# A change to a kernel

A Trainium2 kernel in raw Bass. Each change is traced through the code before it is run; then its result is given, and at the end why.

## The inputs

From the reference program:

~~~python
D_MODEL = 1024
BATCH = 1
SEQ = 256
DEPTH = 2
HEAD_DIM = 64
V_DIM = 2 * HEAD_DIM
ATTN_W = D_MODEL // 2
N_HEADS = ATTN_W // V_DIM
QK_W = N_HEADS * 2 * HEAD_DIM
CONV_W = D_MODEL // 2
CONV_K = 3
N_CONV_GROUPS = 8
D_FF = (((8 * D_MODEL) // 3 + 255) // 256) * 256
NUM_BUCKETS = 32
MAX_EXACT = NUM_BUCKETS // 2
MAX_DISTANCE = 128
Q_BLOCK = 128
NORM_EPS = 1e-6
SUBLN_EPS = 1e-5
COL_SIZES = (QK_W, QK_W, ATTN_W, CONV_W, CONV_W, CONV_W, D_MODEL, D_MODEL)
IN_COLS = sum(COL_SIZES)
kernel_name = "hybrid_diffattn_shortconv_macaron"
_drawn_inputs = setup_inputs
def setup_inputs(seed: int = 0) -> dict:
    key = jax.random.key(seed)
    ks = jax.random.split(key, 24)
    nrm = lambda k, shape, fan_in, s=1.0: jax.random.normal(k, shape, jnp.float32) * (s * fan_in ** -0.5)
    gain = lambda k, shape: 1.0 + 0.05 * jax.random.normal(k, shape, jnp.float32)
    return {
        "x": jax.random.normal(ks[0], (BATCH, SEQ, D_MODEL), jnp.float32),
        "norm_ffn1_g": gain(ks[1], (DEPTH, D_MODEL)),
        "ffn1_w_gate": nrm(ks[2], (DEPTH, D_MODEL, D_FF), D_MODEL),
        "ffn1_w_up": nrm(ks[3], (DEPTH, D_MODEL, D_FF), D_MODEL),
        "ffn1_w_down": nrm(ks[4], (DEPTH, D_FF, D_MODEL), D_FF),
        "norm_mix_g": gain(ks[5], (DEPTH, D_MODEL)),
        "w_in": nrm(ks[6], (DEPTH, D_MODEL, IN_COLS), D_MODEL),
        "lambda_q1": 0.1 * jax.random.normal(ks[7], (DEPTH, HEAD_DIM), jnp.float32),
        "lambda_k1": 0.1 * jax.random.normal(ks[8], (DEPTH, HEAD_DIM), jnp.float32),
        "lambda_q2": 0.1 * jax.random.normal(ks[9], (DEPTH, HEAD_DIM), jnp.float32),
        "lambda_k2": 0.1 * jax.random.normal(ks[10], (DEPTH, HEAD_DIM), jnp.float32),
        "subln_g": gain(ks[11], (DEPTH, V_DIM)),
        "rel_bias": 0.5 * jax.random.normal(ks[12], (NUM_BUCKETS, N_HEADS), jnp.float32),
        "conv_w": nrm(ks[13], (DEPTH, CONV_K, CONV_W), CONV_K),
        "w_branch_attn": nrm(ks[14], (DEPTH, ATTN_W, D_MODEL), ATTN_W),
        "w_branch_conv": nrm(ks[15], (DEPTH, CONV_W, D_MODEL), CONV_W),
        "w_out": nrm(ks[16], (DEPTH, D_MODEL, D_MODEL), D_MODEL),
        "norm_ffn2_g": gain(ks[17], (DEPTH, D_MODEL)),
        "ffn2_w_gate": nrm(ks[18], (DEPTH, D_MODEL, D_FF), D_MODEL),
        "ffn2_w_up": nrm(ks[19], (DEPTH, D_MODEL, D_FF), D_MODEL),
        "ffn2_w_down": nrm(ks[20], (DEPTH, D_FF, D_MODEL), D_FF),
        "final_g": gain(ks[21], (D_MODEL,)),
    }
def setup_inputs(seed=0):
    import zlib
    import numpy as np
    out = dict(_drawn_inputs(seed))
    spreads = {}
    factors = {'lambda_q2': 5.733}
    for name, (base, spread) in spreads.items():
        noise = np.random.default_rng([zlib.crc32(name.encode()), seed]).standard_normal(out[name].shape)
        drawn = base * np.exp(spread * noise) if base else spread * noise
        out[name] = __import__('jax').numpy.asarray(drawn.astype(out[name].dtype))
    for name, factor in factors.items():
        out[name] = (out[name] * factor).astype(out[name].dtype)
    return out
~~~

## The kernel

This version passes the check below. Parts that the changes do not touch are left out, as marked.

~~~python
import math
from contextlib import ExitStack, contextmanager
import numpy as np
import concourse.bass as bass
from concourse import mybir
F32 = mybir.dt.float32
F32R = mybir.dt.float32r
ACT = mybir.ActivationFunctionType
ALU = mybir.AluOpType
AX = mybir.AxisListType
P = 128
D_MODEL, SEQ, DEPTH = 1024, 256, 2
HEAD_DIM = 64
V_DIM = 2 * HEAD_DIM
ATTN_W = D_MODEL // 2
N_HEADS = ATTN_W // V_DIM
QK_W = N_HEADS * 2 * HEAD_DIM
CONV_W = D_MODEL // 2
CONV_K = 3
D_FF = (((8 * D_MODEL) // 3 + 255) // 256) * 256
NUM_BUCKETS = 32
MAX_EXACT = NUM_BUCKETS // 2
MAX_DISTANCE = 128
NORM_EPS = 1e-6
SUBLN_EPS = 1e-5
MASKED = -1.0e30
KT = D_MODEL // P
FT = D_FF // P
QT = SEQ // P
PAIR = 2
COLS = PAIR * P
UK = 4
RING = 4
LEAD = 3
ACCS = 2
IN_COLS = 2 * QK_W + ATTN_W + 3 * CONV_W + 2 * D_MODEL
GU_ITERS = FT // PAIR
DOWN_UNITS = -(-FT // UK)
DOWN_ITERS = KT // PAIR // 2
QKV_ITERS = (2 * QK_W + ATTN_W) // (2 * COLS)
CONV_T = CONV_W // P
HEAD_ITERS = N_HEADS
GATE_ITERS = IN_COLS // (2 * COLS) - QKV_ITERS - HEAD_ITERS
BRANCH_ITERS = KT // PAIR // 2
OUT_ITERS = KT // PAIR // 2
GU_UNITS, QKV_UNITS = 4, 4
DOWN_BODY = 2 * DOWN_UNITS
UNITS_LAYER = (2 * (GU_ITERS * GU_UNITS + DOWN_ITERS * DOWN_BODY)
               + 4 * (QKV_ITERS + HEAD_ITERS + GATE_ITERS + BRANCH_ITERS + OUT_ITERS))
SETS_LAYER = 2 * 2 * (GU_ITERS + DOWN_ITERS) + 2 * (QKV_ITERS + HEAD_ITERS + GATE_ITERS) \
    + 4 * BRANCH_ITERS + 2 * OUT_ITERS
COPIES_LAYER = SETS_LAYER - 4 * BRANCH_ITERS - 2 * OUT_ITERS
XPAIRS = KT // PAIR
NORMS_LAYER = 3
HEAD_STEPS = 6
STEPS_LAYER = 46
BIAS_ZERO = SEQ - 1
BIAS_LEN = SEQ + P
P_MIX, P_FFN2, P_NEXT, P_CONV, P_SUBLN, P_LAM = 0, KT, 2 * KT, 3 * KT, 3 * KT + CONV_K * CONV_T, \
    3 * KT + CONV_K * CONV_T + 1
PARS = P_LAM + 1
def lambda_init(layer):
    return 0.8 - 0.6 * math.exp(-0.3 * layer)
def bucket_places():
    n = np.arange(SEQ, dtype=np.int32)
    nf = np.maximum(n, MAX_EXACT).astype(np.float32)
    large = MAX_EXACT + (np.log(nf / np.float32(MAX_EXACT)) / np.float32(math.log(MAX_DISTANCE / MAX_EXACT))
                         * np.float32(NUM_BUCKETS - MAX_EXACT)).astype(np.int32)
    bucket = np.where(n < MAX_EXACT, n, np.minimum(large, NUM_BUCKETS - 1))
    places = np.zeros((NUM_BUCKETS, BIAS_LEN), np.float32)
    places[bucket, BIAS_ZERO - n] = 1.0
    return places
def at(t):
    return slice(t, t + PAIR) if isinstance(t, int) else bass.ds(t, PAIR)
class Count:
    def __init__(self, start=0):
        self.fixed, self.moving = start, 0
    def add(self, n=1):
        self.fixed += n
        return self.now
    @property
    def now(self):
        return self.moving + self.fixed
@contextmanager
def loop(eng, n, per, first=0):
    with eng.Fori(first, n) as i:
        before = {c: (c.fixed - first * step, c.moving) for c, step in per.items()}
        for c, step in per.items():
            c.fixed, c.moving = c.fixed - first * step, c.moving + i * step
        yield i
        for c, step in per.items():
            fixed, moving = before[c]
            assert c.fixed - fixed == step, (c.fixed - fixed, step)
            c.fixed, c.moving = fixed + n * step, moving
def wait(eng, *pairs):
    for _, value in pairs:
        if not isinstance(value, int):
            eng.compute_val(value)
    for sem, value in pairs:
        eng.wait_ge(sem, value)
def trunk(nc, x, norm_ffn1_g, ffn1_w_gate, ffn1_w_up, ffn1_w_down, norm_mix_g, w_in,
# ... lines 102 to 104 left out
    with ExitStack() as ctx:
        def sb(name, shape, dt=F32):
            return ctx.enter_context(nc.sbuf_tensor(name, [P, *shape], dt))
        def psum(name, shape):
            return ctx.enter_context(nc.psum_tensor(name, [P, *shape], F32))
        def sem(name):
            return ctx.enter_context(nc.semaphore(name))
# ... lines 112 to 119 left out
        proj = sb("proj", [3 * N_HEADS + 1, SEQ])
        late = sb("late", [3 * CONV_T + 2 * KT, SEQ])
        conv_b, conv, conv_in = (late[:, n * CONV_T:(n + 1) * CONV_T, :] for n in range(3))
        gates = late[:, 3 * CONV_T:, :]
        xg = late[:, 0:KT, :]
        x_tok = gates[:, 0:KT, :].rearrange("p k n -> p (k n)").rearrange("p (t d) -> p t d", t=QT)
        y_tok = gates[:, KT:2 * KT, :].rearrange("p k n -> p (k n)").rearrange("p (t d) -> p t d", t=QT)
        bias = sb("bias", [N_HEADS, SEQ + P])
        acc_lo = [sb(f"acc_lo{s}", [PAIR, SEQ]) for s in range(ACCS)]
        sums = [sb(f"sum{s}", [PAIR, SEQ]) for s in range(ACCS)]
        ffn_store = sb("ffn_store", [2 * PAIR, SEQ])
        silu, hid = ffn_store[:, 0:PAIR, :], ffn_store[:, PAIR:, :]
        part = sb("part", [2 * PAIR, SEQ])
        square = sb("square", [PAIR, SEQ])
        square_sum = sb("square_sum", [PAIR, SEQ])
        mean_sq = sb("mean_sq", [SEQ])
        newton = sb("newton", [SEQ])
        inv = sb("inv", [SEQ])
        rstd = sb("rstd", [SEQ])
        half_rstd = sb("half_rstd", [SEQ])
        out_ms, out_inv, out_rstd = (sb(n, [QT]) for n in ("out_ms", "out_inv", "out_rstd"))
        KEYS = SEQ + P
        head_qkv = sb("head_qkv", [3, SEQ])
        logits, expo = (v[:, :, :].rearrange("p k n -> p (k n)")[:, 0:2 * KEYS].rearrange(
            "p (s k) -> p s k", s=2) for v in (ffn_store, part))
        prob = sb("prob", [KEYS])
        row_max = sb("row_max", [QT, 2])
        neg_max = sb("neg_max", [QT, 2])
        row_sum = sb("row_sum", [QT, 2])
        row_inv = sb("row_inv", [QT, 2])
        lam_inv = sb("lam_inv", [QT])
# ... lines 151 to 157 left out
        ident = sb("ident", [P])
        mean_ones = sb("mean_ones", [P])
        pars = sb("pars", [DEPTH, PARS])
        cur = sb("cur", [PARS])
# ... lines 162 to 177 left out
        bias_dram = nc.dram_tensor("bias_scratch", (N_HEADS, P * BIAS_LEN), F32, kind="Internal").ap()
# ... lines 179 to 186 left out
        pv_ps = ps_d[:, SEQ:SEQ + QT * V_DIM].rearrange("p (t d) -> p t d", t=QT)
        msq_ps = ps_c[:, 0:SEQ]
        out_msq_ps = acc[0][:, 0, 0:QT]
        loaded = [sem(f"loaded{s}") for s in range(RING)]
        x_loaded = [sem(f"x_loaded{b}") for b in range(2)]
        gain_loaded, pars_loaded, lam_loaded, table_loaded = (sem(n) for n in (
            "gain_loaded", "pars_loaded", "lam_loaded", "table_loaded"))
        bias_stored, bias_loaded, out_stored = sem("bias_stored"), sem("bias_loaded"), sem("out_stored")
        hi_split = sem("hi_split")
        lo_split = sem("lo_split")
        used = sem("used")
        acc_copied = sem("acc_copied")
        acc_summed = sem("acc_summed")
        gate_ready, silu_done, hid_ready, hid_hi, hid_lo = (sem(n) for n in (
            "gate_ready", "silu_done", "hid_ready", "hid_hi", "hid_lo"))
        x_new, squared, square_added, xg_ready, xm_hi, xm_lo = (sem(n) for n in (
            "x_new", "squared", "square_added", "xg_ready", "xm_hi", "xm_lo"))
        msq_summed, msq_ready, inv_ready = (sem(n) for n in ("msq_summed", "msq_ready", "inv_ready"))
        scored, max_ready, exp_done, prob_ready, prob_turned, prob_copied = (sem(n) for n in (
            "scored", "max_ready", "exp_done", "prob_ready", "prob_turned", "prob_copied"))
        proj_ready, head_copied = sem("proj_ready"), sem("head_copied")
        v_turned, v_copied, pv_done, pv_read = (sem(n) for n in ("v_turned", "v_copied", "pv_done", "pv_read"))
        attn_squared, attn_rstd_ready = sem("attn_squared"), sem("attn_rstd_ready")
        conv_in_ready, conv_started = sem("conv_in_ready"), sem("conv_started")
        out_rstd_ready, pars_ready, onehot_ready = (sem(n) for n in ("out_rstd_ready", "pars_ready", "onehot_ready"))
        attn_ms_ready, attn_inv_ready, attn_scaled, attn_turned, attn_gained, attn_hi = (sem(n) for n in (
            "attn_ms_ready", "attn_inv_ready", "attn_scaled", "attn_turned", "attn_gained", "attn_hi"))
        mix_lo, conv_ready, conv_hi = sem("mix_lo"), sem("conv_ready"), sem("conv_hi")
        gates_done, merged_ready, merged_hi, merged_lo = (sem(n) for n in (
            "gates_done", "merged_ready", "merged_hi", "merged_lo"))
        vec_step, act_step = sem("vec_step"), sem("act_step")
        ident_zeroed, ident_ready, ones_ready = sem("ident_zeroed"), sem("ident_ready"), sem("ones_ready")
        x_turned, lam_multiplied, lam_summed, lam_exped = (sem(n) for n in (
            "x_turned", "lam_multiplied", "lam_summed", "lam_exped"))
        table_ready, bias_spread, bias_rows_ready = sem("table_ready"), sem("bias_spread"), sem("bias_rows_ready")
        bias_copied, lam_diffed = sem("bias_copied"), sem("lam_diffed")
        y_turned = sem("y_turned")
        y_copied = [sem(f"y_copied{e}") for e in range(2)]
        def wide(v):
            return v.unsqueeze(1).to_broadcast([P, PAIR, SEQ])
        def columns(v):
            return v.rearrange("(k p) -> p k", p=P)
        def y_at(b, t):
            return y_tok[:, t, b * COLS:(b + 1) * COLS].rearrange("p (k d) -> p k d", k=PAIR)
        def turned_at(b, t):
            return side[b].rearrange("p (k t d) -> p k t d", k=PAIR, t=QT)[:, :, t]
# ... lines 233 to 237 left out
            def load(src):
                s = slot[0] % RING
                sp.lower_ap_dma(src)
                wait(sp, (lo_split, split.now))
                sp.dma_start(raw[:, s, 0:src.shape[1], :], src).then_inc(loaded[s], 16)
                split.add()
                slot[0] += 1
            def rows(w, l):
                return w[bass.ds(l, 1)].rearrange("o (k p) n -> p (o k) n", p=P)
            def full(w, l, col):
                for k in range(0, KT, UK):
                    load(rows(w, l)[:, k:k + UK, bass.ds(col, COLS)])
            def two_sets(l, wa, a, wb, b, in_turn=False):
                if not in_turn:
                    full(wa, l, a)
                    full(wb, l, b)
                    return
                for k in range(0, KT, UK):
                    load(rows(wa, l)[:, k:k + UK, bass.ds(a, COLS)])
                    load(rows(wb, l)[:, k:k + UK, bass.ds(b, COLS)])
            def down(w, l, col):
                for k in range(0, FT, UK):
                    load(rows(w, l)[:, k:min(k + UK, FT), bass.ds(col, COLS)])
# ... lines 261 to 295 left out
        def _(pool):
            nc.gpsimd.memset(ident[:, :], 0.0).then_inc(ident_zeroed, 1)
            nc.gpsimd.memset(mean_ones[:, :], 1.0 / D_MODEL).then_inc(ones_ready, 1)
            pool.wait_ge(ident_zeroed, 1)
            nc.gpsimd.affine_select(out=ident[:, :], in_=ident[:, :], compare_op=ALU.not_equal, fill=1.0,
# ... lines 301 to 311 left out
            def par(l, at, src):
                pool.dma_start(pars[:, l, at:at + src.shape[1]], src,
                               allow_slow_non_contiguous=True).then_inc(pars_loaded, 16)
            for l in range(DEPTH):
                par(l, P_MIX, columns(norm_mix_g[l]))
# ... lines 317 to 319 left out
                for k in range(CONV_K):
                    par(l, P_CONV + k * CONV_T, columns(conv_w[l, k]))
            pool.wait_ge(bias_copied, 1)
            nc.gpsimd.memset(bias_rows[:, :, BIAS_ZERO + 1:], MASKED).then_inc(bias_rows_ready, 1)
            pool.wait_ge(bias_rows_ready, 1)
# ... lines 325 to 341 left out
        def _(act):
# ... lines 343 to 356 left out
            def hi(tiles=UK):
                s = slot[0] % RING
                wait(act, (loaded[s], loads.now + 16), (used, split.now + 1))
                nc.scalar.copy(w_hi[:, s, 0:tiles, :], raw[:, s, 0:tiles, :]).then_inc(hi_split, 1)
                split.add()
                slot[0] += 1
                if slot[0] % RING == 0:
                    loads.add(16)
            def copy_acc(units):
                s = sets.fixed % ACCS
                units_done.add(units)
                wait(act, (used, units_done.now), (acc_summed, sets.now + 1))
                nc.scalar.copy(acc_lo[s][:, :, :], acc[s][:, :, SEQ:2 * SEQ]).then_inc(acc_copied, 1)
                sets.add()
            def moving_x(t, moving):
                pair.add()
                wait(act, (x_new, pair.now))
                if moving:
                    act.reg_mov(spare, 0)
                nc.scalar.activation(square[:, :, :], xt[:, at(t), :], ACT.Square).then_inc(squared, 1)
                wait(act, (xg_ready, pair.now))
                if moving:
                    act.reg_mov(spare, 0)
                nc.scalar.copy(xm[:, at(t), 0:SEQ], xg[:, at(t), :]).then_inc(xm_hi, 1)
            def norm_root():
                norm.add()
                wait(act, (msq_ready, norm.now))
                nc.scalar.activation(inv[:, :], mean_sq[:, :], ACT.Abs_reciprocal_sqrt).then_inc(inv_ready, 1)
            def have_table(function):
                nc.scalar.activation(table_probe[:, probes.now:probes.now + 1], eps[:, :], function)
                probes.add()
            def two_sets(between=None):
                hi()
                hi()
                if between:
                    hi()
                    between()
                copy_acc(3 if between else 2)
                hi()
                if not between:
                    hi()
                copy_acc(1 if between else 2)
            def ffn():
                def gate_up(i, first):
                    hi()
                    hi()
                    if first:
                        hi()
                        norm_root()
                    copy_acc(3 if first else 2)
                    hi()
                    hidden.add()
                    wait(act, (gate_ready, hidden.now))
                    nc.scalar.activation(silu[:, :, :], sums[0][:, :, :], ACT.Silu).then_inc(silu_done, 1)
                    if not first:
                        hi()
                    copy_acc(1 if first else 2)
                    wait(act, (hid_ready, hidden.now))
                    if not first:
                        act.reg_mov(spare, 0)
                    nc.scalar.copy(hm[:, at(i * PAIR), 0:SEQ], hid[:, :, :]).then_inc(hid_hi, 1)
                gate_up(0, True)
                with loop(act, GU_ITERS, {split: 4, loads: 16, sets: 2, units_done: 4, hidden: 1}, 1) as i:
                    gate_up(i, False)
                with loop(act, DOWN_ITERS, {split: 12, loads: 48, sets: 2, units_done: 12, pair: 2}) as i:
                    for j in range(2):
                        for k in range(DOWN_UNITS):
                            u = k + LEAD
                            hi(FT - UK * (DOWN_UNITS - 1) if u == DOWN_UNITS - 1 else UK)
                        copy_acc(DOWN_UNITS)
                        moving_x(i * (2 * PAIR) + j * PAIR, True)
            act.dma_start(first_g[:, :], columns(norm_ffn1_g[0]), allow_slow_non_contiguous=True) \
                .then_inc(gain_loaded, 16)
            act.dma_start(table[0:NUM_BUCKETS, :], rel_bias).then_inc(table_loaded, 16)
            act.dma_start(onehot[0:NUM_BUCKETS, :], places).then_inc(table_loaded, 16)
            squares = (square_sum, square, acc_lo[0], acc_lo[1])
            for first in range(0, XPAIRS, 2):
                for p in (first, first + 1):
# ... lines 435 to 446 left out
                for p in (first, first + 1):
                    act.wait_ge(x_new, p + 1)
                    nc.scalar.activation(squares[p][:, :, :], xt[:, at(p * PAIR), :],
                                         ACT.Square).then_inc(squared, 1)
            pair.add(XPAIRS)
            act.wait_ge(bias_spread, 1)
            for h in range(N_HEADS):
                last = nc.scalar.copy(bias_rows[:, h, :], side[h][:, 0:BIAS_LEN])
            last.then_inc(bias_copied, 1)
            act.wait_ge(lam_multiplied, 1)
            for s in range(2):
# ... lines 458 to 467 left out
            with loop(act, DEPTH, {split: UNITS_LAYER, loads: 4 * UNITS_LAYER, sets: SETS_LAYER,
# ... lines 469 to 578 left out
                ffn()
            wait(act, (msq_ready, norm.now + 1))
            nc.scalar.activation(out_inv[:, :], out_ms[:, :], ACT.Abs_reciprocal_sqrt).then_inc(inv_ready, 1)
            wait(act, (out_rstd_ready, 1))
# ... lines 583 to 588 left out
        def _(dve):
# ... lines 590 to 601 left out
            def own(ins):
                ins.then_inc(vec_step, 1)
                step.add()
                wait(dve, (vec_step, step.now))
            def lo(tiles=UK):
                s = slot[0] % RING
                wait(dve, (hi_split, split.now + 1))
                nc.vector.tensor_tensor(w_lo[:, s, 0:tiles, :], raw[:, s, 0:tiles, :], w_hi[:, s, 0:tiles, :],
                                        ALU.subtract).then_inc(lo_split, 1)
                split.add()
                slot[0] += 1
            def sum_acc():
                s = sets.fixed % ACCS
                sets.add()
                copies.add()
                wait(dve, (acc_copied, copies.now))
                nc.vector.tensor_tensor(sums[s][:, :, :], acc[s][:, :, 0:SEQ], acc_lo[s][:, :, :],
                                        ALU.add).then_inc(acc_summed, 1)
                wait(dve, (acc_summed, sets.now + ACCS))
                return sums[s][:, :, :]
            def take(out, banks, by, op, last_unit):
                sets.add()
                wait(dve, (used, last_unit))
                nc.vector.tensor_tensor(out, banks[:, :, 0:SEQ], by, op).then_inc(acc_summed, 1)
            def taken():
                wait(dve, (acc_summed, sets.now + ACCS))
            def moving_x(t, gains):
                pair.add()
                x_at, g_at, m_at = (v[:, at(t), :] for v in (xt, xg, xm))
                gain = gains.unsqueeze(2).to_broadcast([P, PAIR, SEQ])
                for ap in (x_at, g_at, gain, m_at[:, :, 0:SEQ], m_at[:, :, SEQ:2 * SEQ]):
                    dve.lower_ap(ap)
                wait(dve, (x_new, pair.now))
                nc.vector.tensor_tensor(g_at, x_at, gain, ALU.mult).then_inc(xg_ready, 1)
                wait(dve, (squared, pair.now))
                nc.vector.tensor_tensor(square_sum[:, :, :], square_sum[:, :, :], square[:, :, :],
                                        ALU.add).then_inc(square_added, 1)
                wait(dve, (xm_hi, pair.now))
                nc.vector.tensor_tensor(m_at[:, :, SEQ:2 * SEQ], g_at, m_at[:, :, 0:SEQ],
                                        ALU.subtract).then_inc(xm_lo, 1)
            def norm_start():
                norm.add()
                wait(dve, (msq_summed, norm.now))
                nc.vector.memset(square_sum[:, :, :], 0.0)
                nc.vector.tensor_scalar(mean_sq[:, :], msq_ps, NORM_EPS, None, ALU.add).then_inc(msq_ready, 1)
            def refine(result, start, square):
                t = newton[:, 0:square.shape[1]]
                own(nc.vector.scalar_tensor_tensor(out=t, in0=start, scalar=-0.5, in1=start, op0=ALU.mult,
                                                   op1=ALU.mult))
                own(nc.vector.tensor_tensor(t, t, square, ALU.mult))
                own(nc.vector.scalar_tensor_tensor(out=result, in0=t, scalar=1.5, in1=start, op0=ALU.add,
                                                   op1=ALU.mult))
            def norm_rstd():
                wait(dve, (inv_ready, norm.now))
                refine(rstd[:, :], inv[:, :], mean_sq[:, :])
            def scaled(target, by):
                summed = sum_acc()
                return nc.vector.tensor_tensor(target, summed, wide(by[:, :]), ALU.mult)
            def ffn(g_next, new_layer=None):
                def gate_up(i, first):
                    lo()
                    lo()
                    if first:
                        norm_start()
                        lo()
                    gate = sum_acc()
                    if first:
                        norm_rstd()
                        nc.vector.tensor_scalar(half_rstd[:, :], rstd[:, :], 0.5, None, ALU.mult)
                    nc.vector.tensor_tensor(gate, gate, wide(rstd[:, :]), ALU.mult).then_inc(gate_ready, 1)
                    lo()
                    if not first:
                        lo()
                    hidden.add()
                    h_at = hm[:, at(i * PAIR), :]
                    if not first:
                        for ap in (h_at[:, :, 0:SEQ], h_at[:, :, SEQ:2 * SEQ]):
                            dve.lower_ap(ap)
                    up = sum_acc()
                    wait(dve, (silu_done, hidden.now))
                    nc.vector.tensor_tensor(hid[:, :, :], up, silu[:, :, :],
                                            ALU.mult).then_inc(hid_ready, 1)
                    wait(dve, (hid_hi, hidden.now))
                    nc.vector.tensor_tensor(h_at[:, :, SEQ:2 * SEQ], hid[:, :, :], h_at[:, :, 0:SEQ],
                                            ALU.subtract).then_inc(hid_lo, 1)
                gate_up(0, True)
                with loop(dve, GU_ITERS, {split: 4, sets: 2, copies: 2, hidden: 1, step: 0}, 1) as i:
                    gate_up(i, False)
                if new_layer is not None:
                    par_at = pars[:, bass.ds(new_layer, 1), :].rearrange("p o n -> p (o n)")
                    dve.wait_ge(pars_ready, DEPTH)
                    nc.vector.tensor_copy(cur[:, :], par_at)
                with loop(dve, DOWN_ITERS, {split: 12, sets: 2, copies: 2, pair: 2, step: 2}) as i:
                    for j in range(2):
                        for k in range(DOWN_UNITS):
                            u = k + LEAD
                            lo(FT - UK * (DOWN_UNITS - 1) if u == DOWN_UNITS - 1 else UK)
                        t = i * (2 * PAIR) + j * PAIR
                        x_at = xt[:, at(t), :]
                        dve.lower_ap(x_at)
                        summed = sum_acc()
                        own(nc.vector.tensor_tensor(summed, summed, wide(half_rstd[:, :]),
                                                    ALU.mult))
                        nc.vector.tensor_tensor(x_at, x_at, summed, ALU.add).then_inc(x_new, 1)
                        moving_x(t, cur[:, bass.ds(i * (2 * PAIR) + (g_next + j * PAIR), PAIR)])
            dve.sem_inc(used, RING)
            dve.sem_inc(lo_split, RING)
            dve.sem_inc(acc_summed, ACCS)
            dve.sem_inc(pv_read, 1)
            dve.sem_inc(square_added, 1)
            dve.wait_ge(gain_loaded, 16)
            for first in range(0, XPAIRS, 2):
                for p in (first, first + 1):
                    dve.wait_ge(x_new, p + 1)
                    nc.vector.tensor_tensor(
                        xg[:, at(p * PAIR), :], xt[:, at(p * PAIR), :],
                        first_g[:, at(p * PAIR)].unsqueeze(2).to_broadcast([P, PAIR, SEQ]),
                        ALU.mult).then_inc(xg_ready, 1)
                if first:
                    lo()
                else:
                    dve.wait_ge(table_loaded, 32)
                    table_at = table[0:NUM_BUCKETS, :].unsqueeze(2).to_broadcast([NUM_BUCKETS, N_HEADS, P])
                    own(nc.vector.tensor_copy(table_hi[0:NUM_BUCKETS, :, :], table_at))
                    nc.vector.tensor_tensor(table_lo[0:NUM_BUCKETS, :, :], table_at, table_hi[0:NUM_BUCKETS, :, :],
                                        ALU.subtract).then_inc(table_ready, 1)
                for p in (first, first + 1):
                    dve.wait_ge(xm_hi, p + 1)
                    nc.vector.tensor_tensor(xm[:, at(p * PAIR), SEQ:2 * SEQ], xg[:, at(p * PAIR), :],
                                            xm[:, at(p * PAIR), 0:SEQ], ALU.subtract).then_inc(xm_lo, 1)
                lo()
            for p, more in enumerate((square, acc_lo[0], acc_lo[1]), 1):
                dve.wait_ge(squared, p + 1)
                dve.wait_ge(square_added, p)
                nc.vector.tensor_tensor(square_sum[:, :, :], square_sum[:, :, :], more[:, :, :],
                                        ALU.add).then_inc(square_added, 1)
            pair.add(XPAIRS)
            with loop(dve, DEPTH, {split: UNITS_LAYER, sets: SETS_LAYER, copies: COPIES_LAYER, pair: 3 * XPAIRS, norm: NORMS_LAYER,
                                   hidden: 2 * GU_ITERS, head: N_HEADS, layers: 1, branch_pairs: XPAIRS,
                                   gated: 2 * BRANCH_ITERS, step: STEPS_LAYER}) as l:
                ffn(P_MIX, l)
                def two_pairs(i, first):
                    lo()
                    lo()
                    if first:
                        norm_start()
                        lo()
                    for j in range(2):
                        p_at = proj[:, at(i * (2 * PAIR) + j * PAIR), :]
                        if not first:
                            dve.lower_ap(p_at)
                        summed = sum_acc()
                        if first and j == 0:
                            norm_rstd()
                        nc.vector.tensor_tensor(p_at, summed, wide(rstd[:, :]), ALU.mult).then_inc(proj_ready, 1)
                        if j == 0:
                            lo()
                            if not first:
                                lo()
                two_pairs(0, True)
                with loop(dve, QKV_ITERS, {split: 4, sets: 2, copies: 2}, 1) as i:
                    two_pairs(i, False)
                dve.wait_ge(bias_loaded, 32)
                with loop(dve, HEAD_ITERS, {split: 4, sets: 2, copies: 2, head: 1, step: HEAD_STEPS}) as h:
                    head.add()
                    b_at = bias[:, bass.ds(h, 1), :].to_broadcast([P, 2, KEYS])
                    dve.lower_ap(b_at)
                    wait(dve, (scored, head.now))
                    own(nc.vector.scalar_tensor_tensor(out=logits[:, :, :], in0=score[:, :, 0:KEYS],
# ... lines 771 to 797 left out
                def gate_pair(i, j):
                    t = (HEAD_ITERS + i) * 2 * PAIR + j * PAIR
                    scaled(late[:, t:t + PAIR, :], rstd)
                def taps(k):
                    d = CONV_K - 1 - k
                    for t in range(CONV_T):
                        tap = P_CONV + k * CONV_T + t
                        last = nc.vector.scalar_tensor_tensor(
                            out=conv[:, t, d:], in0=conv_in[:, t, 0:SEQ - d], scalar=cur[:, tap:tap + 1],
                            in1=conv[:, t, d:], op0=ALU.mult, op1=ALU.add)
                    own(last)
# ... lines 809 to 844 left out
                with loop(dve, BRANCH_ITERS, {split: 4, sets: 4, branch_pairs: 2, gated: 2}) as i:
                    before = split.now - LEAD + RING
                    for g in range(2):
                        gated.add()
                        for j in range(2):
# ... lines 850 to 856 left out
                            if g == 0:
                                wait(dve, (lo_split, split.now + RING))
                                take(p_at, merge_sets[n], g_at, ALU.mult, before + (n + 1))
                            else:
                                take(sums[j][:, :, :], merge_sets[n], g_at, ALU.mult, before + (n + 1))
                                taken()
# ... lines 863 to 869 left out
                        wait(dve, (merged_hi, branch_pairs.now))
                        nc.vector.tensor_tensor(m_at[:, :, SEQ:2 * SEQ], part[:, j * PAIR:(j + 1) * PAIR, :],
                                                m_at[:, :, 0:SEQ], ALU.subtract).then_inc(merged_lo, 1)
                for i in range(OUT_ITERS):
                    before = split.now - LEAD + RING
                    for j in range(2):
                        for _ in range(2 if i else 3 - 2 * j):
                            lo()
                        t = (2 * i + j) * PAIR
                        x_at = xt[:, at(t), :]
                        take(x_at, acc[sets.fixed % ACCS], x_at, ALU.add,
                             before + (2 * (j + 1) if i else 3 + j))
                        taken()
                        dve.sem_inc(x_new, 1)
                        moving_x(t, cur[:, P_FFN2 + t:P_FFN2 + t + PAIR])
                ffn(P_NEXT)
            wait(dve, (msq_summed, norm.now + 1))
            nc.vector.tensor_scalar(out_ms[:, :], out_msq_ps, NORM_EPS, None, ALU.add).then_inc(msq_ready, 1)
            wait(dve, (inv_ready, norm.now + 1))
            refine(out_rstd[:, :], out_inv[:, :], out_ms[:, :])
            dve.sem_inc(out_rstd_ready, 1)
            for b in range(2, XPAIRS):
                dve.wait_ge(y_turned, b + 1)
                for t in range(QT):
                    last = nc.vector.tensor_scalar(y_at(b, t), turned_at(b, t), out_rstd[:, t:t + 1], None, ALU.mult)
                last.then_inc(y_copied[1], 1)
        @block.tensor
        def _(pe):
            unit = Count()
            sets = Count()
            norm = Count()
            pairs = Count()
            hidden = Count()
            head = Count()
# ... lines 904 to 906 left out
            slot = [0]
            def multiply(banks, x_tiles, first, last, *needs, halves=True):
                r = slot[0] % RING
                wait(pe, *needs, (hi_split, unit.now + 1), (lo_split, unit.now + 1 + RING))
                ends = len(x_tiles) - 1
                for k, x in enumerate(x_tiles):
                    for m in range(PAIR):
                        cols = slice(m * P, (m + 1) * P)
                        if halves:
                            nc.tensor.matmul(banks[:, m, :], w_hi[:, r, k, cols], x[:, 0:2 * SEQ],
                                             start=first and k == 0, stop=False, skip_group_check=True)
                        else:
                            for at_x in (0, SEQ):
                                nc.tensor.matmul(banks[:, m, 0:SEQ], w_hi[:, r, k, cols], x[:, at_x:at_x + SEQ],
                                                 start=first and k == 0 and at_x == 0, stop=False,
                                                 skip_group_check=True)
                    for m in range(PAIR):
                        cols = slice(m * P, (m + 1) * P)
                        mm = nc.tensor.matmul(banks[:, m, 0:SEQ], w_lo[:, r, k, cols], x[:, 0:SEQ],
                                              start=False, stop=last and k == ends, skip_group_check=True)
                mm.then_inc(used, 1)
                unit.add()
                slot[0] += 1
            def new_set(banks=None, ahead=ACCS):
                banks = acc[sets.fixed % ACCS] if banks is None else banks
                sets.add()
                wait(pe, (acc_summed, sets.now + ACCS - ahead))
                return banks
            def two_sets(tiles, made, count, in_turn=False, between=None, halves=True):
                banks = [None, None]
                order = [(j, n) for n in range(2) for j in range(2)] if in_turn else \
                    [(j, n) for j in range(2) for n in range(2)]
                for j, n in order:
                    if n == 0:
                        banks[j] = new_set()
                    if between and (j, n) == (0, 1):
                        between()
                    multiply(banks[j], [tiles[:, n * UK + k, :] for k in range(UK)], n == 0, n == 1,
                             (made, count.now - (1 - n) * UK // PAIR), halves=halves)
            def mean_square():
                wait(pe, (square_added, pairs.now), (bias_copied, 1))
                for m in range(PAIR):
                    mm = nc.tensor.matmul(msq_ps, mean_ones[:, :], square_sum[:, m, :], start=(m == 0),
                                          stop=(m == PAIR - 1))
                mm.then_inc(msq_summed, 1)
                norm.add()
            def normed_sets(iterations):
                two_sets(xm, xm_lo, pairs, True, mean_square)
                with loop(pe, iterations, {unit: 4, sets: 2}, 1):
                    two_sets(xm, xm_lo, pairs)
            def ffn():
                normed_sets(GU_ITERS)
                hidden.add(GU_ITERS)
                with loop(pe, DOWN_ITERS, {unit: 12, sets: 2}):
                    for _ in range(2):
                        s = new_set()
                        for n in range(DOWN_UNITS):
                            tiles = range(n * UK, min((n + 1) * UK, FT))
                            multiply(s, [hm[:, k, :] for k in tiles], n == 0, n == DOWN_UNITS - 1,
                                     (hid_lo, hidden.now - (FT - 1 - tiles[-1]) // PAIR))
                pairs.add(XPAIRS)
            pe.wait_ge(ident_ready, 1)
            for b in range(XPAIRS):
                pe.wait_ge(x_loaded[b // 2], 16)
                for k in range(2):
                    for t in range(QT):
                        col = (k * QT + t) * P
                        kt = 2 * b + k
                        mm = nc.tensor.transpose(acc[b // 2][:, b % 2, col:col + P],
                                                 x_tok[:, t, kt * P:(kt + 1) * P], ident[:, :])
                mm.then_inc(x_turned, 1)
            pairs.add(XPAIRS)
            pe.wait_ge(table_ready, 1)
            pe.wait_ge(onehot_ready, 1)
            for h in range(N_HEADS):
                for n, part_of in enumerate((table_hi, table_lo)):
                    mm = nc.tensor.matmul(side[h][:, 0:BIAS_LEN], part_of[0:NUM_BUCKETS, h, :],
                                          onehot_r[0:NUM_BUCKETS, :], start=n == 0, stop=n == 1)
            mm.then_inc(bias_spread, 1)
            pe.wait_ge(x_new, XPAIRS)
            with loop(pe, DEPTH, {unit: UNITS_LAYER, sets: SETS_LAYER, norm: NORMS_LAYER, pairs: 3 * XPAIRS,
                                  hidden: 2 * GU_ITERS, head: N_HEADS, layers: 1,
                                  branch_pairs: XPAIRS, mixes: 2}):
                ffn()
                normed_sets(QKV_ITERS)
                def first_unit():
                    multiply(new_set(), [xm[:, k, :] for k in range(UK)], True, False)
                def other_units():
                    multiply(acc[(sets.fixed - 1) % ACCS], [xm[:, k, :] for k in range(UK, KT)], False, True)
                    first_unit()
                    multiply(acc[(sets.fixed - 1) % ACCS], [xm[:, k, :] for k in range(UK, KT)], False, True)
                first_unit()
                with loop(pe, HEAD_ITERS, {unit: 4, sets: 2, head: 1}):
                    head.add()
                    wait(pe, (head_copied, head.now + layers.now))
                    for sm in range(2):
                        half = slice(sm * HEAD_DIM, (sm + 1) * HEAD_DIM)
                        nc.tensor.matmul(score[:, sm, 0:SEQ], head_qkv[half, 0, P:SEQ], head_qkv[half, 1, :],
                                         start=True, stop=True)
                        mm = nc.tensor.matmul(score[:, sm, SEQ:KEYS], head_qkv[half, 0, 0:P],
                                              head_qkv[half, 1, 0:P], start=True, stop=True)
                    mm.then_inc(scored, 1)
                    wait(pe, (pv_read, head.now))
                    for t in range(QT):
                        mm = nc.tensor.transpose(v_ps[:, t * V_DIM:(t + 1) * V_DIM],
                                                 head_qkv[:, 2, t * P:(t + 1) * P], ident[:, :])
                    mm.then_inc(v_turned, 1)
                    other_units()
                    wait(pe, (prob_ready, head.now))
                    for b in range(KEYS // P):
                        mm = nc.tensor.transpose(prob_t_ps[:, b * P:(b + 1) * P], prob[:, b * P:(b + 1) * P],
                                                 ident[:, :])
                    mm.then_inc(prob_turned, 1)
                    first_unit()
                    wait(pe, (v_copied, head.now), (prob_copied, head.now))
                    for k in range(QT):
                        nc.tensor.matmul(pv_ps[:, 1, :], prob_t[:, k * P:(k + 1) * P], v_tok[:, k, :],
                                         start=(k == 0), stop=(k == QT - 1))
                    nc.tensor.matmul(pv_ps[:, 0, :], prob_t[:, SEQ:KEYS], v_tok[:, 0, :], start=True,
                                     stop=True).then_inc(pv_done, 1)
                with loop(pe, GATE_ITERS - 1, {unit: 4, sets: 2}):
                    other_units()
                    first_unit()
                layers.add()
                wait(pe, (attn_scaled, layers.now))
                for h in range(N_HEADS):
                    for t in range(QT):
                        col = ((h % 2) * QT + t) * P
                        mm = nc.tensor.transpose(side[h // 2][:, col:col + P], attn[:, h, t, :], ident[:, :])
                mm.then_inc(attn_turned, 1)
                other_units()
                mixes.add(2)
# ... lines 1039 to 1048 left out
            for b in range(XPAIRS):
                pe.wait_ge(xg_ready, pairs.now - (XPAIRS - 1 - b))
                for k in range(2):
                    for t in range(QT):
                        col = (k * QT + t) * P
                        mm = nc.tensor.transpose(side[b][:, col:col + P], xg[:, 2 * b + k, t * P:(t + 1) * P],
                                                 ident[:, :])
                mm.then_inc(y_turned, 1)
            wait(pe, (square_added, pairs.now))
            for t in range(QT):
                for m in range(PAIR):
                    mm = nc.tensor.matmul(out_msq_ps[:, t:t + 1], square_sum[:, m, t * P:(t + 1) * P],
                                          mean_ones[:, 0:1], start=(m == 0), stop=(m == PAIR - 1))
            mm.then_inc(msq_summed, 1)
_INS = ["x", "norm_ffn1_g", "ffn1_w_gate", "ffn1_w_up", "ffn1_w_down", "norm_mix_g", "w_in", "lambda_q1",
        "lambda_k1", "lambda_q2", "lambda_k2", "subln_g", "rel_bias", "conv_w", "w_branch_attn",
        "w_branch_conv", "w_out", "norm_ffn2_g", "ffn2_w_gate", "ffn2_w_up", "ffn2_w_down", "final_g"]
def kernel(**inputs):
# ... lines 1067 to 1072 left out
    for name in _INS + ["places"]:
        a = bucket_places() if name == "places" else _np.ascontiguousarray(inputs[name])
        arrays[f"in_{name}_dram"] = a
        args.append(nc.dram_tensor(f"in_{name}_dram", a.shape, _mybir.dt.from_np(a.dtype), kind="ExternalInput").ap())
    out = nc.dram_tensor("out_0_dram", (1, SEQ, D_MODEL), F32, kind="ExternalOutput").ap()
# ... lines 1078 to 1081 left out
~~~

## The check

Each version is built for the chip and then run in the instruction-level simulator with its race detector on. The run must end, and the outputs must be finite and agree with the reference within bounds. A version can fail by a data race, a semaphore race, a deadlock, NaN or inf, wrong values, a read of memory that it has not written, or a refusal by the build. The simulator fills memory that was never written with NaN and refuses most reads of bytes that still belong to an earlier tile.

## Change 1, to the kernel above

~~~diff
--- before.py
+++ after.py
@@ -132,6 +132,7 @@
         part = sb("part", [2 * PAIR, SEQ])
         square = sb("square", [PAIR, SEQ])
         square_sum = sb("square_sum", [PAIR, SEQ])
+        square_one = sb("square_one", [SEQ])
         mean_sq = sb("mean_sq", [SEQ])
         newton = sb("newton", [SEQ])
         inv = sb("inv", [SEQ])
@@ -201,6 +202,7 @@
             "gate_ready", "silu_done", "hid_ready", "hid_hi", "hid_lo"))
         x_new, squared, square_added, xg_ready, xm_hi, xm_lo = (sem(n) for n in (
             "x_new", "squared", "square_added", "xg_ready", "xm_hi", "xm_lo"))
+        square_joined = sem("square_joined")
         msq_summed, msq_ready, inv_ready = (sem(n) for n in ("msq_summed", "msq_ready", "inv_ready"))
         scored, max_ready, exp_done, prob_ready, prob_turned, prob_copied = (sem(n) for n in (
             "scored", "max_ready", "exp_done", "prob_ready", "prob_turned", "prob_copied"))
@@ -390,8 +392,9 @@
                 hi()
                 if between:
                     hi()
+                copy_acc(3 if between else 2)
+                if between:
                     between()
-                copy_acc(3 if between else 2)
                 hi()
                 if not between:
                     hi()
@@ -402,8 +405,10 @@
                     hi()
                     if first:
                         hi()
+                        wait(act, (square_joined, norm.now + 1))
+                    copy_acc(3 if first else 2)
+                    if first:
                         norm_root()
-                    copy_acc(3 if first else 2)
                     hi()
                     hidden.add()
                     wait(act, (gate_ready, hidden.now))
@@ -651,6 +656,10 @@
                 own(nc.vector.tensor_tensor(t, t, square, ALU.mult))
                 own(nc.vector.scalar_tensor_tensor(out=result, in0=t, scalar=1.5, in1=start, op0=ALU.add,
                                                    op1=ALU.mult))
+            def join_squares():
+                wait(dve, (square_added, pair.now))
+                nc.vector.tensor_tensor(square_one[:, :], square_sum[:, 0, :], square_sum[:, 1, :],
+                                        ALU.add).then_inc(square_joined, 1)
             def norm_rstd():
                 wait(dve, (inv_ready, norm.now))
                 refine(rstd[:, :], inv[:, :], mean_sq[:, :])
@@ -662,10 +671,10 @@
                     lo()
                     lo()
                     if first:
-                        norm_start()
                         lo()
                     gate = sum_acc()
                     if first:
+                        norm_start()
                         norm_rstd()
                         nc.vector.tensor_scalar(half_rstd[:, :], rstd[:, :], 0.5, None, ALU.mult)
                     nc.vector.tensor_tensor(gate, gate, wide(rstd[:, :]), ALU.mult).then_inc(gate_ready, 1)
@@ -704,6 +713,7 @@
                                                     ALU.mult))
                         nc.vector.tensor_tensor(x_at, x_at, summed, ALU.add).then_inc(x_new, 1)
                         moving_x(t, cur[:, bass.ds(i * (2 * PAIR) + (g_next + j * PAIR), PAIR)])
+                join_squares()
             dve.sem_inc(used, RING)
             dve.sem_inc(lo_split, RING)
             dve.sem_inc(acc_summed, ACCS)
@@ -736,6 +746,7 @@
                 nc.vector.tensor_tensor(square_sum[:, :, :], square_sum[:, :, :], more[:, :, :],
                                         ALU.add).then_inc(square_added, 1)
             pair.add(XPAIRS)
+            join_squares()
             with loop(dve, DEPTH, {split: UNITS_LAYER, sets: SETS_LAYER, copies: COPIES_LAYER, pair: 3 * XPAIRS, norm: NORMS_LAYER,
                                    hidden: 2 * GU_ITERS, head: N_HEADS, layers: 1, branch_pairs: XPAIRS,
                                    gated: 2 * BRANCH_ITERS, step: STEPS_LAYER}) as l:
@@ -744,7 +755,6 @@
                     lo()
                     lo()
                     if first:
-                        norm_start()
                         lo()
                     for j in range(2):
                         p_at = proj[:, at(i * (2 * PAIR) + j * PAIR), :]
@@ -752,6 +762,7 @@
                             dve.lower_ap(p_at)
                         summed = sum_acc()
                         if first and j == 0:
+                            norm_start()
                             norm_rstd()
                         nc.vector.tensor_tensor(p_at, summed, wide(rstd[:, :]), ALU.mult).then_inc(proj_ready, 1)
                         if j == 0:
@@ -882,6 +893,7 @@
                         taken()
                         dve.sem_inc(x_new, 1)
                         moving_x(t, cur[:, P_FFN2 + t:P_FFN2 + t + PAIR])
+                join_squares()
                 ffn(P_NEXT)
             wait(dve, (msq_summed, norm.now + 1))
             nc.vector.tensor_scalar(out_ms[:, :], out_msq_ps, NORM_EPS, None, ALU.add).then_inc(msq_ready, 1)
@@ -939,16 +951,14 @@
                 for j, n in order:
                     if n == 0:
                         banks[j] = new_set()
-                    if between and (j, n) == (0, 1):
+                    if between and (j, n) == (1, 1):
                         between()
                     multiply(banks[j], [tiles[:, n * UK + k, :] for k in range(UK)], n == 0, n == 1,
                              (made, count.now - (1 - n) * UK // PAIR), halves=halves)
             def mean_square():
-                wait(pe, (square_added, pairs.now), (bias_copied, 1))
-                for m in range(PAIR):
-                    mm = nc.tensor.matmul(msq_ps, mean_ones[:, :], square_sum[:, m, :], start=(m == 0),
-                                          stop=(m == PAIR - 1))
-                mm.then_inc(msq_summed, 1)
+                wait(pe, (square_joined, norm.now + 1), (bias_copied, 1))
+                nc.tensor.matmul(msq_ps, mean_ones[:, :], square_one[:, :], start=True,
+                                 stop=True).then_inc(msq_summed, 1)
                 norm.add()
             def normed_sets(iterations):
                 two_sets(xm, xm_lo, pairs, True, mean_square)
~~~

### Trace

1. The hunks in order, without judgement.
 - `square_one` is a new SBUF tensor `[P, SEQ]` in F32, 1 KiB per partition.
 - `square_joined` is a new semaphore.
 - ACT `two_sets`: `between()` moves behind `copy_acc(3)`.
 - ACT `gate_up`: when `first`, a wait on `square_joined` is added, and `norm_root()` moves behind `copy_acc(3)`.
 - DVE: the new `join_squares` reads both halves of `square_sum` and writes `square_one`.
 - DVE `gate_up` and `two_pairs`: `norm_start()` moves behind the first `sum_acc()`.
 - `join_squares()` is called at the end of `ffn`, after the prelude, and after the OUT loop.
 - PE `two_sets`: `between` moves from (0,1) to (1,1).
 - PE `mean_square`: it waits on `square_joined` and issues one matmul over `square_one` into `msq_ps`.

2. Is the new operand defined and legal? The join is a VectorE `tensor_tensor` on three F32 SBUF views of 128 partitions by 256 elements, all from partition 0. The matmul takes `mean_ones` [128,128] and `square_one` [128,256] from SBUF and writes 256 fp32 to PSUM, which is half a bank. Both instructions have the form of ones already in the code. `start=True, stop=True` on a single matmul replaces the two-step accumulation, and the value is the same sum up to rounding. The extra 1 KiB is small; the allocations in the left-out lines prevent forming a total.

3. Do the counts of `square_joined` match the norms? The prelude gives 1. In layer 0, `ffn(P_MIX, l)` gives 2, the call after OUT gives 3, and `ffn(P_NEXT)` gives 4; layer 1 gives 5, 6 and 7. On PE, `wait(pe, (square_joined, norm.now + 1)...)` runs with `norm.now` equal to 0, 1, 2 in layer 0 and 3, 4, 5 in layer 1, so it asks for 1 to 6. The ACT wait falls only in FFN entries, before `norm.add()` inside `norm_root`, and asks for 1, 3, 4, 6. Each number belongs to the join directly before that norm. All increments come from VectorE, so no wait can be met by a different source. The seventh join has no reader; the tail reads `square_sum` itself.

4. Does the join read finished sums? It begins with `wait(dve, (square_added, pair.now))`. In the prelude `dve.sem_inc(square_added, 1)` plus three adds give 4, and `pair.add(XPAIRS)` makes `pair.now` 4. The third add is therefore complete, and through its predecessors so are the ACT squares. After the first DOWN loop the values are 8 and 8, because `moving_x` increments each once per pair. After OUT they are 12 and 12, and after the second FFN 16 and 16. Layer 1 starts at `pair` = 12 + 4 = 16. This is an explicit wait; the Trainium skill's Vector engine page says the DRAIN does not make a same-engine read-after-write safe.

5. Can `square_one` be rewritten while PE reads it? The next join comes after `norm_start`, whose `wait(dve, (msq_summed, norm.now))` is met by the matmul that read it. For norm 1, `msq_summed` reaches 1 before DVE goes on to the down units and join 2. Likewise `memset(square_sum)` follows that wait, and the matmul follows `square_joined`, so the join's read is complete before the clearing. The next accumulation is behind `inv_ready`, which follows `msq_ready`, whose instruction sits after the memset on the same in-order engine. That write-after-read chain holds.

6. Does the reordering deadlock on the first trip? PE order is (0,0), (1,0), (0,1), mean square, (1,1). ACT performs three `hi()` before `copy_acc(3)`. With LEAD 3, units 1 to 3 were already split, so these are units 4, 5 and 6. The sixth needs `used >= 6`, which is RING 4 plus two finished units. PE units 1 and 2 depend on no norm. `copy_acc(3)` needs three finished units, and the third is (0,1), which is exactly the end of set 0. Had `between` stayed at (0,1), DVE's later `norm_start` would still have been reachable; at (1,1) set 0 needs no norm at all.

7. Then DVE: three `lo()` need hi_split of units 4 to 6, all issued before ACT's copy. `sum_acc` takes `acc_copied` 1. `norm_start` needs `msq_summed` 1; PE gets there after unit 3 with `square_joined` 1 already given before DVE entered the layer. ACT `norm_root` needs `msq_ready`, DVE `norm_rstd` needs `inv_ready`. PE unit (1,1) is unit 4, split by the first `hi`/`lo` of this entry. Nothing waits backwards. ACT's new wait on `square_joined` sits behind its three `hi()`, and the join precedes all DVE `lo()` calls of the entry, so no cycle forms there either.

8. Middle and last trips: QKV entry on DVE, `two_pairs(0, True)`, has the same order, with ACT `two_sets(between)` copying set 0 before the root. The ACT call for QKV is in the left-out lines; the printed pattern of three hi, copy 3, between, one hi, copy 1 fits PE's four units. FFN2 uses joins 3 and 6 in the same way. The added calls are outside the inner counted loops and do not use `own`, so `step: STEPS_LAYER` and the DOWN loop's `step: 2` still balance.

9. Which protection did the moved `norm_root` wait carry? In the prelude, `squares = (square_sum, square, acc_lo[0], acc_lo[1])`, so VectorE reads `acc_lo` as squares. ACT's `copy_acc(3)` now overwrites `acc_lo[0]` before the root. Without another wait, its `acc_summed` condition would be met by the initial increments while the square adds might be running. The added `wait(act, (square_joined, norm.now + 1))` asks for 1; the join is behind `square_added` 4, so the reads of both `acc_lo` tensors are over. In QKV no such alias exists, because `moving_x` puts its squares only in `square`.

10. PSUM: `msq_ps` lies in `ps_c`, a separate buffer from `acc`; its exact bank declaration is left out. `bias_copied` remains in PE's wait, so ACT's reads of `side` in the prelude are over. VectorE's earlier `take` reads in the merge phase precede the join after OUT. VectorE's read of `msq_ps` is delayed by one `sum_acc`, but still precedes `proj_ready`; PE's head work waits on `head_copied`, whose producing lines are partly left out. Set 0 is summed from `acc[0]` while PE writes unit (1,1) into `acc[1]`. No new overlap follows from the printed lines.

11. Values: `sums[0]` is complete when `sum_acc` returns, since it waits for its own `acc_summed`, and neither `norm_start` nor `refine` writes it. Scaling by `rstd` still follows `own` in `refine`. The final norm waits `square_added` at `pairs.now` and reads an uncleared `square_sum`, because the last join only reads it.

12. Weighing: no certain fault was found. The riskiest new access is ACT's early write of `acc_lo[0]`, closed by the `square_joined` wait before `copy_acc`. What remains is space and left-out lines. The forecast is a pass.

Verdict before the run: it passes the check (chance of passing: 90 in 100).

### Result

The version passed the check. It also gave the right result on a Trainium2 chip.

## Why change 1 passed

A near version failed with a data race:

~~~text
RaceCondition: Single-core race (core 0)
WRITE(acc_lo0) without proper synchronization with prior op READ(acc_lo0) which is DVE instruction #15, but this WRITE is only synchronized with DVE instructions through #13.
Prior Instruction I-1779 : DVE TensorTensor wait:S[square_added]>=2 out=[dt.float32@square_sum_set:[[512, 128], [1, 512]]] in=[dt.float32@square_sum_set:[[512, 128], [1, 512]], dt.float32@acc_lo0_set:[[512, 128], [1, 512]]] op=AluOpType.add  update:S[square_added]++1
[cut]
~~~

From that version to this one:

~~~diff
--- before.py
+++ after.py
@@ -406,4 +406,5 @@
                     if first:
                         hi()
+                        wait(act, (square_joined, norm.now + 1))
                     copy_acc(3 if first else 2)
                     if first:
~~~

The most fragile place is the first FFN entry, where `squares = (square_sum, square, acc_lo[0], acc_lo[1])` makes `acc_lo` an input of VectorE's prelude sums. `copy_acc(3)` writes `acc_lo[0]`. Its `acc_summed` condition is already met by `dve.sem_inc(acc_summed, ACCS)`, and `used`, beyond its initial `RING`, asks here for three finished PE units, none of which waits for VectorE work later than the third prelude `lo()`, so neither covers those reads.

Before the change, `norm_root()` stood ahead of the copy. Its `msq_ready` wait came after the mean square, hence after `square_added` 4. With the root moved behind the copy, `wait(act, (square_joined, norm.now + 1))` does this work: value 1 is given by `join_squares`, which first waits for `square_added` at 4, so both `acc_lo` reads have ended.

The near version lacks only that wait. Its message names a READ of `acc_lo0` by I-1779, with `wait:S[square_added]>=2`: the add of `acc_lo[0]` into `square_sum`. The unordered WRITE is covered only through DVE instruction #13, while the read is #15. The message does not print the writer; it is likely ACT's `copy_acc(3)`. The rule, a write must wait for the completion of an earlier read on another engine, comes from the message and the code.

The trace in hindsight. The forecast was right. Step 9 decided it: it found the `acc_lo` alias, saw that the initial `acc_summed` increments protect nothing, and named the `square_joined` wait; the near version's race confirms it. Recounted: joins 1 to 7; ACT asks for 1, 3, 4, 6; `square_added` and `pair` agree at 4, 8, 12, 16; the sixth unit needs `used` 6. Step 8 rested on a left-out ACT call for QKV, and step 10 on the left-out bank layout of `ps_c` and the `head_copied` producers. Step 2 left the space total open. The pass settles the build and these orderings in the simulator, and the chip run gave the right result.

To carry over. When a wait is moved behind a write on the same engine, list every earlier reader of the written buffer, including one-time prelude aliases, and check which remaining wait covers each. A wait that the initial increments of a semaphore pre-incremented for the steady state already meet does not cover a prelude read when those increments are issued ahead of that read.
